# A change to a kernel

A Trainium2 kernel in raw Bass. Each change is traced through the code before it is run; then its result is given, and at the end why.

## The inputs

From the reference program:

~~~python
D_MODEL = 1024
BATCH = 1
SEQ = 512
DEPTH = 1
HEAD_DIM = 64
N_Q_HEADS = D_MODEL // HEAD_DIM
N_KV_HEADS = N_Q_HEADS // 4
D_CONV = D_MODEL
CONV_WIDTH = 3
WINDOW = 128
BLOCK = 128
D_FF = ((8 * D_MODEL // 3 + 127) // 128) * 128
EPS = 1e-6
SPLITS = [D_CONV, D_CONV, D_CONV,
          N_Q_HEADS * HEAD_DIM, N_KV_HEADS * HEAD_DIM, N_KV_HEADS * HEAD_DIM,
          D_MODEL, D_MODEL]
D_IN = sum(SPLITS)
kernel_name = "hybrid_gated_conv_swa_encoder_block"
_drawn_inputs = setup_inputs
def setup_inputs(seed: int = 0) -> dict:
    key = jax.random.key(seed)
    ks = jax.random.split(key, 16)
    nrm = jax.random.normal
    f32 = jnp.float32
    L, D = DEPTH, D_MODEL
    return {
        "x": nrm(ks[0], (BATCH, SEQ, D), f32),
        "c": nrm(ks[1], (BATCH, D), f32),
        "w_ada": nrm(ks[2], (L, D, 6 * D), f32) * (0.5 * D ** -0.5),
        "b_ada": nrm(ks[3], (L, 6 * D), f32) * 0.01,
        "norm1_gain": 1.0 + 0.02 * nrm(ks[4], (L, D), f32),
        "w_in": nrm(ks[5], (L, D, D_IN), f32) * D ** -0.5,
        "conv_w": nrm(ks[6], (L, CONV_WIDTH, D_CONV), f32) * CONV_WIDTH ** -0.5,
        "q_gain": 1.0 + 0.02 * nrm(ks[7], (L, HEAD_DIM), f32),
        "k_gain": 1.0 + 0.02 * nrm(ks[8], (L, HEAD_DIM), f32),
        "sink": 0.5 * nrm(ks[9], (L, N_Q_HEADS), f32),
        "w_o": nrm(ks[10], (L, D, D), f32) * D ** -0.5,
        "norm2_gain": 1.0 + 0.02 * nrm(ks[11], (L, D), f32),
        "w_up": nrm(ks[12], (L, D, 2 * D_FF), f32) * D ** -0.5,
        "ffn_conv_w": nrm(ks[13], (L, CONV_WIDTH, D_FF), f32) * CONV_WIDTH ** -0.5,
        "ffn_conv_b": 0.01 * nrm(ks[14], (L, D_FF), f32),
        "w_down": nrm(ks[15], (L, D_FF, D), f32) * D_FF ** -0.5,
    }
def setup_inputs(seed=0):
    import zlib
    import numpy as np
    out = dict(_drawn_inputs(seed))
    spreads = {}
    factors = {'b_ada': 4.606,
     'norm1_gain': 7.692,
     'q_gain': 200.0,
     'k_gain': 200.0,
     'sink': 8.0,
     'norm2_gain': 64.0,
     'ffn_conv_b': 200.0}
    for name, (base, spread) in spreads.items():
        noise = np.random.default_rng([zlib.crc32(name.encode()), seed]).standard_normal(out[name].shape)
        drawn = base * np.exp(spread * noise) if base else spread * noise
        out[name] = __import__('jax').numpy.asarray(drawn.astype(out[name].dtype))
    for name, factor in factors.items():
        out[name] = (out[name] * factor).astype(out[name].dtype)
    return out
~~~

## The kernel

This version passes the check below. Parts that the changes do not touch are left out, as marked.

~~~python
import concourse.bass as bass
from concourse import mybir
from contextlib import ExitStack
import numpy as np
class Tally:
    def __init__(self, eng, sem):
        self.eng, self.sem, self.n, self.turn = eng, sem, 0, 0
    def enter(self, i, per):
        self.start, self.per, self.turn = self.n, per, i * per
    def leave(self, turns):
        assert self.n - self.start == self.per, (self.n - self.start, self.per)
        self.n, self.turn = self.start + turns * self.per, 0
# ... lines 13 to 15 left out
    def link(self, ins):
        self.inc(ins)
        self.eng.wait_ge(self.sem, self.turn + self.n)
def encoder_block(nc, x, c, w_ada, b_ada, norm1_gain, w_in, conv_w, q_gain, k_gain, sink, w_o,
                  norm2_gain, w_up, ffn_conv_w, ffn_conv_b, w_down, out):
    fp32, f32r = mybir.dt.float32, mybir.dt.float32r
    ALU, ACT, AX = mybir.AluOpType, mybir.ActivationFunctionType, mybir.AxisListType
    MUL, ADD, SUB, MAX = ALU.mult, ALU.add, ALU.subtract, ALU.max
    P = 128
    S, D = x.shape[1], x.shape[2]
    KT = D // P
    NB = S // P
    HD = q_gain.shape[1]
    H = D // HD
    KV = H // 4
    HG = H // KV
    FF = w_down.shape[1]
    FT = FF // P
    PC = 2 * P
    EPS = 1e-6
    BAND = 3 * P
    MASKED = -1e35
    GELU_C, GELU_S = 0.044715, float(np.sqrt(2 / np.pi))
    RS = 1.0 / np.sqrt(HD)
    COL_B, COL_C, COL_U, COL_Q = 0, D, 2 * D, 3 * D
    COL_K = 4 * D
    COL_V = COL_K + KV * HD
    COL_GA = COL_V + KV * HD
# ... lines 44 to 50 left out
    CH = [8, 8, FT - 16]
    P_END = P_DOWN + len(CH) * (D // PC)
    PA_C, PA_B, PA_G1, PA_G2, PA_CW = 0, KT, 7 * KT, 8 * KT, 9 * KT
    PA_QG, PA_KG = 12 * KT, 12 * KT + 1
    ROWS1 = 12 * KT + 2
    PA_FW, PA_FB = ROWS1, ROWS1 + 3 * FT
# ... lines 57 to 62 stand in the diff
    out_v = out[0].rearrange("(b p) n -> p b n", p=P)
    ctx = ExitStack()
    with ctx:
        def sb(name, shape, dt=fp32, into=ctx):
            return into.enter_context(nc.sbuf_tensor(name, shape, dt))
        def sem(name):
            return ctx.enter_context(nc.semaphore(name))
        h_hi = sb("h_hi", [P, KT, S], f32r)
        h_lo = sb("h_lo", [P, KT, S], f32r)
        xT = sb("xT", [P, KT, S])
        w_raw = sb("w_raw", [P, 2, 8, PC])
        w_hi = sb("w_hi", [P, 2, 2, 8, P], f32r)
        w_lo = sb("w_lo", [P, 2, 2, 8, P], f32r)
        par = sb("par", [P, ROWS1 + ROWS2])
        mod = sb("mod", [P, 6 * KT])
        amp = sb("amp", [P, 2, KT])
        c_act = sb("c_act", [P, 2, KT])
        ident = sb("ident", [P, P])
        ones = sb("ones", [P, P])
        sink_b = sb("sink_b", [P, H])
        ndist = sb("ndist", [P, BAND])
        st = sb("st", [P, 8, 16])
        sm = sb("sm", [P, 7, NB, HG])
        a_buf = sb("a_buf", [P, 2, S])
        b_buf = sb("b_buf", [P, 2, S])
        y_buf = sb("y_buf", [P, 2, S])
        pad_f = sb("pad_f", [P, 2 * (S + 2)])
        pad = [pad_f[:, u * (S + 2):(u + 1) * (S + 2)] for u in range(2)]
        start = ExitStack()
        x_nat = sb("x_nat", [P, NB, D], into=start)
# ... lines 93 to 98 stand in the diff
        k_st = sb("k_st", [P, 2, KV, S], f32r, into=mixer)
        v_nat = sb("v_nat", [P, NB, KV * HD], into=mixer)
        q_st = sb("q_st", [P, HG, S], f32r, into=mixer)
        v_hi = sb("v_hi", [P, NB, 2, HD], f32r, into=mixer)
        v_lo = sb("v_lo", [P, NB, 2, HD], f32r, into=mixer)
        bias = sb("bias", [P, HG, BAND], into=mixer)
        prob = sb("prob", [P, 2, HG, BAND], into=mixer)
        pt_hi = sb("pt_hi", [P, 2, HG * P], f32r, into=mixer)
        pt_lo = sb("pt_lo", [P, 2, HG * P], f32r, into=mixer)
        ada = sb("ada", [P, 2, D], into=mixer)
        acc = sb("acc", [P, D], into=mixer)
        mixer.close()
        k_nat = prob[:, 0, :, :].rearrange("p h j -> p (h j)")[:, 0:NB * KV * HD]
        k_sq = prob[:, 1, :, :].rearrange("p h j -> p (h j)")[:, 0:NB * KV * HD]
        k_T = merged[:, 0:2, :]
        channel = ExitStack()
        g_hi = sb("g_hi", [P, FT, S], f32r, into=channel)
        g_lo = sb("g_lo", [P, FT, S], f32r, into=channel)
        channel.close()
        par_rows = w_raw[:, 1, :, :].rearrange("p k n -> p (k n)")
        bank = [ctx.enter_context(nc.psum_tensor(f"bank{i}", [P, S], fp32)) for i in range(8)]
        SC, TB, OB, MB = (2, 3), (4, 5), 6, 7
        par_in, sink_in = sem("par_in"), sem("sink_in")
        c_in = sem("c_in")
        x_in = [sem(f"x_in{b}") for b in range(NB)]
        ada0_in = [sem(f"ada0_in{k}") for k in range(RING)]
# ... lines 125 to 127 left out
        const_done = sem("const_done")
        dist_done = sem("dist_done")
        bias_done = sem("bias_done")
        hi_ready = sem("hi_ready")
        lo_ready = sem("lo_ready")
        units_done = sem("units_done")
        par_t, par_c = sem("par_transposed"), sem("par_copied")
# ... lines 135 to 140 stand in the diff
        var_ready, root_ready = sem("var_ready"), sem("root_ready")
        kn_ready, kt_done, kh_done, kl_done = sem("k_normed"), sem("k_transposed"), sem("k_high"), sem("k_low")
        g_act, g_dve = sem("drained_by_act"), sem("drained_by_dve")
        score_free, t_free, o_free, m_free = sem("score_free"), sem("t_free"), sem("o_free"), sem("m_free")
# ... lines 145 to 158 left out
        act_done, dve_done, pool_done = sem("act_steps"), sem("dve_steps"), sem("pool_steps")
# ... lines 160 to 164 left out
        block = ctx.enter_context(nc.Block())
        @block.sync
        def _(sp):
            def load(i, per, n, src):
# ... lines 169 to 184 stand in the diff
            load(None, 0, 1, wi[:, :, COL_V:COL_V + PC])
            with sp.Fori(1, KV + 1) as g1:
                g = g1 - 1
# ... lines 188 to 194 stand in the diff
                load(None, 0, P_WO + n, wo[:, :, n * PC:(n + 1) * PC])
            with sp.Fori(1, FF // PC + 1) as j1:
                j = j1 - 1
                for n in range(2):
                    load(j, 2, P_UP + n, wu[:, :, bass.ds(j1 * PC + (n * FF - PC), PC)])
            with sp.Fori(1, 3) as i1:
# ... lines 201 to 205 left out
        def _(pool):
            steps = Tally(pool, pool_done)
            def low(i, per, n):
                for u in range(2):
                    pool.wait_ge(hi_ready, at(i, 2 * per, 2 * n + u + 1))
                    pool.tensor_tensor(w_lo[:, n % 2, u], w_raw[:, n % 2, :, u * P:(u + 1) * P],
                                       w_hi[:, n % 2, u], SUB).then_inc(lo_ready, 1)
            steps.link(pool.memset(ident[:, :], 0.0))
            pool.affine_select(out=ident[:, :], in_=ident[:, :], compare_op=ALU.not_equal, fill=1.0, base=0,
                               pattern=[[-1, P]], channel_multiplier=1).then_inc(const_done, 1)
            pool.memset(ones[:, :], 1.0).then_inc(const_done, 1)
            pool.iota(ndist[:, :], pattern=[[-1, BAND]], base=P, channel_multiplier=1,
                      allow_small_or_imprecise_dtypes=True).then_inc(const_done, 1)
            pool.wait_ge(dist_done, 1)
            steps.link(pool.affine_select(out=ndist[:, :], in_=ndist[:, :], compare_op=ALU.is_ge, fill=MASKED,
                                          base=2 * P, pattern=[[-1, BAND]], channel_multiplier=1))
# ... lines 222 to 232 stand in the diff
                    if n == 5:
                        pool.wait_ge(score_free, g * (NB * HG) + (NB * HG + 2))
                    low(g, NM, P_MIX + n + 1)
                    if n == 5:
                        pool.tensor_scalar(bias[:, :, :], bias[:, :, :], 2.0 ** (-8 * HG // H), 1.0,
                                           MUL, MUL).then_inc(bias_done, 1)
            for k in range(KT - 2):
                pool.wait_ge(m_hi, k + 1)
                pool.tensor_tensor(h_lo[:, k, :], merged[:, k, :], h_hi[:, k, :], SUB).then_inc(m_lo, 1)
            for n in range(P_WO + 1, P_UP + 2):
                low(None, 0, n)
            with pool.Fori(0, FF // PC) as j:
                for n in range(2):
                    low(j, 2, P_UP + n + 2)
            for n in range(P_DOWN + 2, P_END):
                low(None, 0, n)
        @block.scalar
        def _(act):
            steps = Tally(act, act_done)
            def high(i, per, n, units=(0, 1)):
                act.wait_ge(w_in_slot[n % 2], at(i, 16 * per // 2, 16 * (n // 2) + 16))
                if n >= 2:
                    act.wait_ge(units_done, at(i, 2 * per, 2 * n - 2))
# ... lines 256 to 276 stand in the diff
                               accum_out=st[:, 0, b:b + 1]).then_inc(x_sq, 1)
            roots = 0
            def root(i, per, n, cols, src, dst):
                act.wait_ge(var_ready, at(i, per, n + 1))
                act.activation(st[:, dst, 0:cols], st[:, src, 0:cols], ACT.Sqrt).then_inc(root_ready, 1)
            root(None, 0, 0, NB, 1, 2)
# ... lines 283 to 295 stand in the diff
            for b in range(NB):
                act.activation(k_nat[:, b * PC:(b + 1) * PC], bank[b][:, 0:PC], ACT.Copy).then_inc(g_act, 1)
            high(None, 0, 2)
            root(None, 0, 1, NB * KV, 1, 2)
            act.wait_ge(units_done, 4)
            act.activation(v_nat[:, 2, :], bank[6][:, 0:PC], ACT.Copy).then_inc(o_free, 1)
            for j in range(KV):
                act.wait_ge(score_free, j // 2 + 1)
                a = (j % 2) * HD
                for o in range(2):
                    act.activation(k_st[o * HD:(o + 1) * HD, 0, j, :], k_T[a:a + HD, j // 2, :],
                                   ACT.Copy).then_inc(kh_done, 1)
            with act.Fori(0, KV) as g:
# ... lines 309 to 311 left out
                def query(u):
                    unit(u)
                    act.wait_ge(mix_free, g * 2 + 2)
                    act.activation(y_buf[:, u, :], bank[u][:, :], ACT.Copy).then_inc(g_act, 1)
                    act.wait_ge(g_act, g * 8 + (NB + u + 1))
                    for o in range(2):
                        r = slice(o * HD, (o + 1) * HD)
                        act.activation(q_st[r, 2 * u + o, :], y_buf[r, u, :], ACT.Copy).then_inc(q_hi, 1)
                def squares(u):
                    act.wait_ge(ssq_done, g * 2 + (u + 1))
                    act.activation(b_buf[:, u, :], bank[TB[u]][:, :], ACT.Square).then_inc(q_sq, 1)
                def conv_c(u):
                    unit(2 + u)
                    act.activation(a_buf[:, u, :], bank[u][:, :], ACT.Copy).then_inc(g_act, 1)
                def exps(b):
                    w = BAND if 0 < b < NB - 1 else 2 * P
                    act.wait_ge(shift_ready, g * NB + (b + 1))
                    for h in range(HG):
                        act.activation(prob[:, b % 2, h, 0:w], prob[:, b % 2, h, 0:w], ACT.Exp,
                                       bias=sm[:, 1, b, h:h + 1], accum_out=sm[:, 3, b, h:h + 1]).then_inc(exp_done, 1)
                    act.activation(sm[:, 4, b, :], sm[:, 2, b, :], ACT.Exp).then_inc(exp_done, 1)
                def turned_high(ts):
                    for t in ts:
                        act.wait_ge(t_done, g * NT + (t + 1))
                        act.activation(pt_hi[:, t % 2, :], bank[TB[t % 2]][:, :], ACT.Copy).then_inc(pt_h, 1)
                def heads_out(b):
                    act.wait_ge(pv_done, g * NB + (b + 1))
                    for o in range(2):
                        r = slice(o * HD, (o + 1) * HD)
                        act.activation(y_buf[r, :, b * P:(b + 1) * P],
                                       bank[OB][r, :].rearrange("p (u o q) -> p u o q", u=2, o=2)[:, :, o, :],
                                       ACT.Copy, scale=0.5).then_inc(o_free, 1)
                def gate(n):
# ... lines 345 to 347 left out
                    act.activation(b_buf[:, n % 2, :], bank[n % 2][:, :], ACT.Tanh, scale=0.5).then_inc(g_act, 1)
# ... lines 349 to 376 left out
                gate(10)
                heads_out(3)
                gate(11)
            act.wait_ge(units_done, 2 * P_WO)
# ... lines 381 to 386 stand in the diff
                    if f in (4, 5):
                        act.wait_ge(b_free, f - 3)
                    else:
                        act.wait_ge(x2_done, f + 1 if f < 4 else f - 1)
                    if f >= 2:
                        act.wait_ge(sum_done, max(f - 2, 1))
                    act.activation(b_buf[:, f % 2, :], xT[:, f, :],
# ... lines 394 to 396 left out
            for f in range(KT):
                act.wait_ge(t2_done, f + 1)
                act.activation(h_hi[:, f, :], a_buf[:, f % 2, :], ACT.Identity,
                               bias=mod[:, 3 * KT + f:3 * KT + f + 1]).then_inc(h2_h, 1)
            with act.Fori(0, FF // PC) as j:
                U = 2 * P_UP
                for u in range(2):
                    act.wait_ge(units_done, j * 4 + (U + u + 1))
                    act.activation(pad[u][:, 1:S + 1], bank[2 + u][:, :], ACT.Copy).then_inc(a_free, 1)
                high(j, 2, P_UP + 2)
                for u in range(2):
                    act.wait_ge(conv_done, j * 2 + (u + 1))
                    act.activation(b_buf[:, u, :], a_buf[:, u, :], ACT.Square).then_inc(f_sq, 1)
                for u in range(2):
                    act.wait_ge(z_done, j * 2 + (u + 1))
                    act.activation(b_buf[:, u, :], b_buf[:, u, :], ACT.Tanh,
                                   scale=GELU_C * GELU_S).then_inc(f_th, 1)
                high(j, 2, P_UP + 3)
            def store(q):
# ... lines 416 to 418 left out
                for u in range(2):
                    act.wait_ge(yt_done, 2 * q + u + 1)
                    act.activation(stage[:, :, u * P:(u + 1) * P],
                                   bank[4 + 2 * (q % 2) + u][:, :].rearrange("p (b n) -> p b n", b=NB),
                                   ACT.Copy).then_inc(a_free, 1)
                act.wait_ge(a_free, 2 + 2 * FF // PC + 2 * q + 2)
                act.dma_start(out_v[:, :, q * PC:(q + 1) * PC], stage).then_inc(out_dma[q % 2], 16)
            stages = [b_buf[:, :, :].rearrange("p u s -> p (u s)").rearrange("p (b n) -> p b n", b=NB),
# ... lines 427 to 440 left out
        def _(pe):
# ... lines 442 to 445 left out
            pe.wait_ge(const_done, 1)
            pe.wait_ge(c_in, 16)
            pe.transpose(bank[5][:, 0:KT], par_rows[0:KT, 0:P], ident[0:KT, 0:KT]).then_inc(c_t, 1)
            for b in range(NB):
                pe.wait_ge(x_in[b], 16)
            for m in range(KT):
                if m >= 4:
                    pe.wait_ge(xt_out, m - 3)
                for b in range(NB):
                    mm = pe.transpose(bank[m % 4][:, b * P:(b + 1) * P], x_nat[:, b, m * P:(m + 1) * P], ident[:, :])
                mm.then_inc(xt_done, 1)
                if m == 3:
# ... lines 458 to 473 stand in the diff
                    for b in range(NB):
                        dst = bank[4 * n + b][:, 0:PC].rearrange("p (u n) -> p u n", u=2)
                        t = slice(b * P, (b + 1) * P)
                        mm = three(dst, h_hi[:, k, t], h_lo[:, k, t], w_hi[:, n, :, k, :], w_lo[:, n, :, k, :],
# ... lines 478 to 488 stand in the diff
            pe.wait_ge(kn_ready, 1)
            for f in range(2):
                for b in range(NB):
                    mm = pe.transpose(bank[SC[f]][:, b * P:(b + 1) * P],
                                      k_nat[:, b * PC + f * P:b * PC + (f + 1) * P], ident[:, :])
                mm.then_inc(kt_done, 1)
            with pe.Fori(0, KV) as g:
                def unit_waits(n):
                    pe.wait_ge(lo_ready, g * (2 * NM) + (2 * P_MIX + n + 1))
# ... lines 498 to 501 left out
                def unit_half(n, a):
                    s, u = (n // 2) % 2, n % 2
                    for k in range(4 * a, 4 * a + 4):
                        mm = three(bank[u][:, :], w_hi[:, s, u, k, :], w_lo[:, s, u, k, :],
                                   h_hi[:, k, :], h_lo[:, k, :], k == 0, k == KT - 1)
                    if a:
                        mm.then_inc(units_done, 1)
                def query_turn(u):
                    pe.wait_ge(g_act, g * 8 + (NB + u + 1))
                    pe.wait_ge(t_free, g * NT + 2)
                    for b in range(NB):
                        mm = pe.transpose(bank[TB[u]][:, b * P:(b + 1) * P], y_buf[:, u, b * P:(b + 1) * P],
                                          ident[:, :])
                    mm.then_inc(ssq_done, 1)
                def scores(b, hs):
                    j0, j1 = max(b - 1, 0) * P, min(b + 2, NB) * P
                    for h in hs:
# ... lines 519 to 521 left out
                        for p in range(2):
                            mm = pe.matmul(dst, q_st[:, h, b * P:(b + 1) * P],
                                           k_st[:, p, bass.ds(g, 1), j0:j1].rearrange("p a n -> p (a n)"),
                                           start=(p == 0), stop=(p == 1))
                        mm.then_inc(s_done, 1)
                def turn(b, i):
# ... lines 528 to 530 left out
                    for h in range(HG):
                        mm = pe.transpose(bank[TB[t % 2]][:, h * P:(h + 1) * P],
                                          prob[:, b % 2, h, i * P:(i + 1) * P], ident[:, :])
                    mm.then_inc(t_done, 1)
                def values(b, i):
# ... lines 536 to 539 left out
                        pe.wait_ge(o_free, g * (2 * NB) + (2 * b + 1))
                    kb = max(b - 1, 0) + i
                    last = i == len(TS[b]) - 1
                    mm = three(bank[OB][:, :], v_hi[:, kb], v_lo[:, kb], pt_hi[:, t % 2, :], pt_lo[:, t % 2, :],
                               i == 0, last)
# ... lines 545 to 551 stand in the diff
                                          acc[:, (a * HT + f) * P:(a * HT + f + 1) * P], ident[:, :])
                    mm.then_inc(mod_done, 1)
                for slot in range(4 * NM):
                    if slot in (3, 5):
                        query_turn((slot - 3) // 2)
# ... lines 557 to 578 left out
            def tile_k(n, u, k, dst, rhs, k_off, first, last):
                return three(bank[dst][:, :], w_hi[:, n % 2, u, k, :], w_lo[:, n % 2, u, k, :],
                             rhs[0][:, k_off + k, :], rhs[1][:, k_off + k, :], first, last)
            def arriving(i, per, n, banks, rhs, arrival):
                pe.wait_ge(lo_ready, at(i, 2 * per, 2 * n + 2))
                for k in range(KT):
                    pe.wait_ge(*arrival(k))
                    for u in range(2):
                        mm = tile_k(n, u, k, banks[u], rhs, 0, k == 0, k == KT - 1)
                        if k == KT - 1:
                            mm.then_inc(units_done, 1)
            def pair(i, per, n, banks, rhs, kn=8, k_off=0, first=True, last=True):
                for u in range(2):
                    pe.wait_ge(lo_ready, at(i, 2 * per, 2 * n + u + 1))
                    for k in range(kn):
                        mm = tile_k(n, u, k, banks[u], rhs, k_off, first and k == 0, last and k == kn - 1)
                    mm.then_inc(units_done, 1)
# ... lines 596 to 601 left out
            for b in range(NB):
                mm = pe.transpose(bank[0][:, b * P:(b + 1) * P], y_buf[:, 0, b * P:(b + 1) * P], ident[:, :])
            mm.then_inc(ss_done, 1)
            pe.wait_ge(diag_done, NB)
            pe.matmul(bank[1][:, :], ones[:, :], y_buf[:, 1, :], start=True, stop=True).then_inc(r_done, 1)
# ... lines 607 to 611 left out
            with pe.Fori(0, 2) as i:
                def turn_out(q):
                    for u in range(2):
                        pe.wait_ge(ffn_tiles, i * 4 + (FT + 2 * q + u + 1))
                        pe.wait_ge(a_free, i * 4 + (2 + FT - 2 + 2 * q))
                        for b in range(NB):
                            mm = pe.transpose(bank[4 + 2 * q + u][:, b * P:(b + 1) * P],
                                              (a_buf, y_buf)[q][:, u, b * P:(b + 1) * P], ident[:, :])
                        mm.then_inc(yt_done, 1)
                for q in range(2):
                    for cc in range(3):
                        if cc == 0:
                            pe.wait_ge(ffn_tiles, i * 4 + (FT - 2 + 2 * q))
                        if cc == 2:
                            pe.wait_ge(ffn_tiles, FT)
# ... lines 627 to 632 left out
        def _(dve):
            steps = Tally(dve, dve_done)
            def rsqrt(i, per, n, cols, ss, scale, dst, fold=1.0):
                v, s, r, t = (st[:, m, 0:cols] for m in (1, 2, 3, 4))
                dve.tensor_scalar(v, ss, scale, EPS, MUL, ADD).then_inc(var_ready, 1)
                dve.wait_ge(root_ready, at(i, per, n + 1))
                steps.link(dve.reciprocal(r, s))
                steps.link(dve.tensor_tensor(t, r, r, MUL))
                steps.link(dve.tensor_tensor(t, t, v, MUL))
                steps.link(dve.tensor_scalar(t, t, -0.5 * fold, 1.5 * fold, MUL, ADD))
                steps.link(dve.tensor_tensor(dst, r, t, MUL))
            for u in range(2):
                dve.memset(pad_f[:, u * (S + 2):(u + 1) * (S + 2)], 0.0).then_inc(mix_free, 1)
            dve.wait_ge(const_done, 3)
            steps.link(dve.tensor_scalar(a_buf[:, 0, 0:BAND], ndist[:, :], -1.0, None, MUL))
            dve.tensor_tensor(ndist[:, :], ndist[:, :], a_buf[:, 0, 0:BAND], ALU.min).then_inc(dist_done, 1)
            dve.wait_ge(c_th, 1)
            steps.link(dve.scalar_tensor_tensor(c_act[:, 0, :], c_act[:, 1, :], 1.0, bank[5][:, 0:KT], ADD, MUL))
            steps.link(dve.tensor_scalar(c_act[:, 0, :], c_act[:, 0, :], 0.5, None, MUL))
            dve.wait_ge(x_sq, NB)
            rsqrt(None, 0, 0, NB, st[:, 0, 0:NB], 1.0 / D, st[:, 5, 0:NB])
            for b in range(NB):
                dve.tensor_scalar(y_buf[:, 1, b * P:(b + 1) * P], ident[:, :], st[:, 5, b:b + 1], None,
                                  MUL).then_inc(xd_done, 1)
            def gemv0(n):
                a, k = n // KT, n % KT
                dve.wait_ge(ada0_in[n % RING], 16 * (n // RING) + 16)
# ... lines 660 to 666 stand in the diff
            def normed(k):
                dve.wait_ge(xt_out, k + 1)
                dve.wait_ge(xr_done, 1)
                steps.inc(dve.tensor_tensor(hT[:, k, :], xT[:, k, :], bank[4][:, :], MUL))
# ... lines 671 to 708 stand in the diff
            rsqrt(None, 0, 1, NB * KV, st[:, 0, 0:NB * KV], 1.0 / HD, st[:, 6, :])
            dve.tensor_tensor(k_nat.rearrange("p (a d) -> p a d", d=HD), k_nat.rearrange("p (a d) -> p a d", d=HD),
                              st[:, 6, :].unsqueeze(2).to_broadcast([P, NB * KV, HD]), MUL).then_inc(kn_ready, 1)
            dve.wait_ge(units_done, 4)
            for b, done in ((0, t_free), (1, t_free), (3, m_free)):
                dve.tensor_copy(v_nat[:, b, :], bank[4 + b][:, 0:PC]).then_inc(done, 1)
            for f in range(2):
                dve.wait_ge(kt_done, f + 1)
                dve.tensor_scalar(k_T[:, f, :], bank[SC[f]][:, :], par[:, PA_KG:PA_KG + 1], par[:, PA_QG:PA_QG + 1],
                                  MUL, MUL).then_inc(score_free, 1)
            dve.wait_ge(score_free, 2)
            for j in range(KV):
                a = (j % 2) * HD
                dve.wait_ge(kh_done, 2 * j + 2)
                for o in range(2):
                    dve.tensor_tensor(k_st[o * HD:(o + 1) * HD, 1, j, :], k_T[a:a + HD, j // 2, :],
                                      k_st[a:a + HD, 0, j, :], SUB).then_inc(kl_done, 1)
# ... lines 726 to 729 left out
            dve.wait_ge(sink_in, 16)
            with dve.Fori(0, KV) as g:
                steps.enter(g, STEPS)
                def gemv(k):
                    dve.wait_ge(ada_in[k % 2], g * (8 * KT) + (16 * (k // 2) + 16))
# ... lines 735 to 741 stand in the diff
                def stage_values():
                    v = v_nat[:, :, bass.ds(g * HD, HD)]
                    for o in range(2):
                        steps.inc(dve.tensor_scalar(v_hi[:, :, o, :], v, 1.0, None, MUL))
                    dve.wait_ge(dve_done, steps.turn + steps.n)
                    for o in range(2):
                        dve.tensor_tensor(v_lo[:, :, o, :], v, v_hi[:, :, o, :], SUB).then_inc(v_staged, 1)
                def query_low(u):
                    dve.wait_ge(q_hi, g * HG + (2 * u + 2))
                    for o in range(2):
                        r, w = slice(o * HD, (o + 1) * HD), slice((1 - o) * HD, (2 - o) * HD)
                        dve.tensor_tensor(q_st[w, 2 * u + o, :], y_buf[r, u, :], q_st[r, 2 * u + o, :],
                                          SUB).then_inc(q_lo, 1)
                def query_sums(u):
                    dve.wait_ge(q_sq, g * 2 + (u + 1))
                    steps.link(dve.tensor_reduce(st[:, 0, :].rearrange("p (b h) -> p b h", b=NB)[:, :, 2 * u:2 * u + 2],
                                                 b_buf[:, u, :].rearrange("p (b h d) -> p b h d", b=NB, h=2),
                                                 AX.X, ADD))
                def query_norm():
                    rsqrt(g, 1, 2, NB * HG, st[:, 0, :], 1.0 / HD, sm[:, 6, :, :].rearrange("p b h -> p (b h)"), RS)
                def ada_sums(a):
                    dve.wait_ge(mod_done, g * 2 + (4 + a + 1))
                    dve.tensor_reduce(st[:, 7, a * HT:(a + 1) * HT],
                                      bank[MB][:, :].rearrange("p (f n) -> p f n", n=P), AX.X, ADD).then_inc(m_free, 1)
                def take(b, hs):
                    w = P * len(TS[b])
                    c0 = P if b == 0 else 0
                    for h in hs:
# ... lines 770 to 772 left out
                        dve.scalar_tensor_tensor(prob[:, b % 2, h, 0:w], bank[SC[h % 2]][:, 0:w], sm[:, 6, b, h:h + 1],
                                                 bias[:, h, c0:c0 + w], MUL, ADD).then_inc(score_free, 1)
                def shift(b):
                    w = P * len(TS[b])
                    dve.wait_ge(score_free, g * (NB * HG) + (b * HG + HG + 2))
                    steps.link(dve.tensor_reduce(sm[:, 0, b, :], prob[:, b % 2, :, 0:w], AX.X, MAX))
                    steps.link(dve.tensor_tensor(sm[:, 0, b, :], sm[:, 0, b, :], sink_b[:, bass.ds(g * HG, HG)], MAX))
                    steps.link(dve.tensor_scalar(sm[:, 1, b, :], sm[:, 0, b, :], -1.0, None, MUL))
                    dve.tensor_tensor(sm[:, 2, b, :], sm[:, 1, b, :], sink_b[:, bass.ds(g * HG, HG)],
                                      ADD).then_inc(shift_ready, 1)
                def normalise(b):
                    w = P * len(TS[b])
                    dve.wait_ge(exp_done, g * (NB * (HG + 1)) + (b + 1) * (HG + 1))
                    steps.link(dve.tensor_tensor(sm[:, 5, b, :], sm[:, 3, b, :], sm[:, 4, b, :], ADD))
                    steps.link(dve.reciprocal(sm[:, 5, b, :], sm[:, 5, b, :]))
# ... lines 788 to 790 left out
                def turned_low(ts):
                    for t in ts:
                        dve.wait_ge(pt_h, g * NT + (t + 1))
                        dve.tensor_tensor(pt_lo[:, t % 2, :], bank[TB[t % 2]][:, :], pt_hi[:, t % 2, :],
                                          SUB).then_inc(t_free, 1)
# ... lines 796 to 799 left out
                def taps(u):
                    def w(tap):
                        return par[:, bass.ds(g * 2 + (PA_CW + tap * KT + u), 1)]
                    dve.wait_ge(g_dve, g * 4 + (u + 1))
                    steps.link(dve.tensor_scalar(a_buf[:, u, :], pad[u][:, 0:S], w(0), None, MUL))
                    for tap in (1, 2):
                        steps.link(dve.scalar_tensor_tensor(a_buf[:, u, :], pad[u][:, tap:tap + S], w(tap),
                                                            a_buf[:, u, :], MUL, ADD))
# ... lines 808 to 811 left out
                def gate_a(u):
                    dve.wait_ge(g_dve, g * 4 + (u + 3))
                    dve.wait_ge(g_act, g * 8 + (NB + 5 + u))
                    dve.scalar_tensor_tensor(a_buf[:, u, :], b_buf[:, u, :], 1.0, a_buf[:, u, :],
                                             ADD, MUL).then_inc(ma_done, 1)
                def merge(u):
                    dve.wait_ge(g_act, g * 8 + (NB + 7 + u))
                    dve.wait_ge(ma_done, g * 2 + (u + 1))
                    steps.link(dve.scalar_tensor_tensor(b_buf[:, u, :], b_buf[:, u, :], 1.0, y_buf[:, u, :], ADD, MUL))
                    dve.tensor_tensor(merged[:, bass.ds(g * 2 + u, 1), :].rearrange("p a n -> p (a n)"),
                                      b_buf[:, u, :], a_buf[:, u, :], ADD).then_inc(mix_free, 1)
# ... lines 823 to 868 left out
                steps.link(dve.tensor_tensor(mod[:, bass.ds(g * KT + 2 * KT, KT)], st[:, 7, 0:KT],
                                             par[:, bass.ds(g * KT + (PA_B + 2 * KT), KT)], ADD))
# ... lines 871 to 874 left out
            steps.link(dve.scalar_tensor_tensor(amp[:, 1, :], mod[:, 4 * KT:5 * KT], 1.0, par[:, PA_G2:PA_G2 + KT],
                                                ADD, MUL))
            for k in range(KT - 2, KT):
                dve.wait_ge(m_hi, k + 1)
                dve.tensor_tensor(h_lo[:, k, :], merged[:, k, :], h_hi[:, k, :], SUB).then_inc(m_lo_dve, 1)
            for f in range(KT):
                dve.wait_ge(units_done, 2 * P_WO + f + 1)
                dve.scalar_tensor_tensor(xT[:, f, :], bank[f][:, :], mod[:, 2 * KT + f:2 * KT + f + 1], xT[:, f, :],
                                         MUL, ADD).then_inc(b_free if f in (4, 5) else x2_done, 1)
                if f >= 1:
# ... lines 885 to 889 left out
                    square_add(dve, g_, sum_done, y_buf, b_buf, ADD)
            dve.wait_ge(x2_sq, KT - 2)
            square_add(dve, KT - 1, sum_done, y_buf, b_buf, ADD)
            dve.wait_ge(ss_done, 1)
            steps.link(dve.tensor_reduce(st[:, 0, 0:NB], bank[0][:, :].rearrange("p (b n) -> p b n", n=P), AX.X, ADD))
            rsqrt(None, 0, 2 + KV, NB, st[:, 0, 0:NB], 1.0 / D, st[:, 5, 0:NB])
# ... lines 896 to 899 left out
            def h2_low(f):
                dve.wait_ge(h2_h, f + 1)
                dve.scalar_tensor_tensor(h_lo[:, f, :], a_buf[:, f % 2, :], mod[:, 3 * KT + f:3 * KT + f + 1],
                                         h_hi[:, f, :], ADD, SUB).then_inc(h2_ready, 1)
# ... lines 904 to 911 left out
            with dve.Fori(0, FF // PC) as j:
                steps.enter(j, STEPS_UP)
                for u in range(2):
# ... lines 915 to 920 left out
                    dve.scalar_tensor_tensor(a_buf[:, u, :], pad[u][:, 2:S + 2], w(PA_FW + 2 * FT), a_buf[:, u, :],
                                             MUL, ADD).then_inc(conv_done, 1)
                for u in range(2):
                    dve.wait_ge(f_sq, j * 2 + (u + 1))
                    dve.scalar_tensor_tensor(b_buf[:, u, :], b_buf[:, u, :], 1.0 / GELU_C, a_buf[:, u, :],
                                             ADD, MUL).then_inc(z_done, 1)
# ... lines 927 to 933 left out
                for u in range(2):
# ... lines 935 to 938 left out
                    dve.tensor_tensor(lo, y_buf[:, u, :], hi, SUB).then_inc(ffn_tiles, 1)
                steps.leave(FF // PC)
            with dve.Fori(0, 2) as i:
                for q in range(2):
                    for u in range(2):
                        f = 2 * q + u
                        dve.wait_ge(units_done, i * 12 + (2 * P_DOWN + 6 * q + 4 + u + 1))
                        dve.scalar_tensor_tensor((a_buf, y_buf)[q][:, u, :], bank[2 * q + u][:, :],
                                                 mod[:, bass.ds(i * 4 + (5 * KT + f), 1)],
                                                 xT[:, bass.ds(i * 4 + f, 1), :].rearrange("p a n -> p (a n)"),
                                                 MUL, ADD).then_inc(ffn_tiles, 1)
def square_add(dve, f, sum_done, y_buf, b_buf, ADD):
    if f == 0:
        return
    if f == 1:
        ins = dve.tensor_tensor(y_buf[:, 0, :], b_buf[:, 0, :], b_buf[:, 1, :], ADD)
    else:
        dve.wait_ge(sum_done, f - 1)
        ins = dve.tensor_tensor(y_buf[:, 0, :], y_buf[:, 0, :], b_buf[:, f % 2, :], ADD)
# ... lines 958 to 976 left out
~~~

## The check

Each version is built for the chip and then run in the instruction-level simulator with its race detector on. The run must end, and the outputs must be finite and agree with the reference within bounds. A version can fail by a data race, a semaphore race, a deadlock, NaN or inf, wrong values, a read of memory that it has not written, or a refusal by the build. The simulator fills memory that was never written with NaN and refuses most reads of bytes that still belong to an earlier tile. The race detector takes semaphore waits and drains, with what follows from them, as order. Queue order serves between TensorE's matmuls and transposes, except in the row-tile case below; on another engine it does not order a compute instruction's write after an earlier compute instruction's read, whatever the distance. It also counts as data races, when nothing orders them, two engines on one PSUM bank and 32-partition quadrant, reads included; two matmuls from different row tiles of one tiling mode into one bank and quadrant; and two Pool instructions in which different Q7 cores both read or both write the same 16 partitions, the cores being counted from each operand's start partition. A wait on an engine's compute instruction covers its earlier compute instructions. Most reads of SBUF or PSUM bytes last written under another tensor's name are refused, padding included.

## Change 1, to the kernel above

~~~diff
--- before.py
+++ after.py
@@ -57,6 +57,10 @@
     ROWS2 = 4 * FT
     HT = KT // 2
     RING = 8
+    PE_CHUNKS = [[1, 3, 5, 7], [1, 3]]
+    PE_ADA = [a * KT + k for a in range(2) for k in PE_CHUNKS[a]]
+    DVE_ADA = [n for n in range(2 * KT) if n not in PE_ADA]
+    G0 = len(DVE_ADA)
     def k_rows(w):
         return w[0].rearrange("(k p) n -> p k n", p=P)
     wi, wo, wu, wd = k_rows(w_in), k_rows(w_o), k_rows(w_up), k_rows(w_down)
@@ -93,6 +97,7 @@
         hT = sb("hT", [P, KT, S], into=start)
         ada0 = sb("ada0", [P, RING, 2, D // 2], into=start)
         acc0 = sb("acc0", [P, 2, 2, D // 2], into=start)
+        c_b = sb("c_b", [P, HT, P], into=start)
         start.close()
         mixer = ExitStack()
         merged = sb("merged", [P, KT, S], into=mixer)
@@ -135,6 +140,7 @@
         c_t, c_th = sem("c_transposed"), sem("c_tanh")
         x_sq = sem("x_squared")
         xd_done, xr_done = sem("x_diag"), sem("x_rstd_spread")
+        cb_done, pe_ada, mod_read, amp_done = sem("c_spread"), sem("ada_used_by_pe"), sem("mod_read"), sem("amp_done")
         xt_done, xt_out = sem("x_transposed"), sem("xt_copied")
         gemv_done, mod_done = sem("gemv_done"), sem("mod_summed")
         h_f, h_h, h_ready = sem("h_float"), sem("h_high"), sem("h_ready")
@@ -169,16 +175,35 @@
                 if n >= 2:
                     sp.wait_ge(lo_ready, at(i, 2 * per, 2 * n - 2))
                 sp.dma_start(w_raw[:, n % 2, 0:src.shape[1], :], src).then_inc(w_in_slot[n % 2], 16)
+            def parameters():
+                rows = KT
+                for src, n in ((b_ada, 6 * KT), (norm1_gain, KT), (norm2_gain, KT), (conv_w[0], 3 * KT)):
+                    sp.dma_start(par_rows[rows:rows + n, 0:P],
+                                 src.rearrange("a (f p) -> (a f) p", p=P)).then_inc(par_in, 16)
+                    rows += n
+                for r, src in enumerate((q_gain, k_gain)):
+                    for a in range(2):
+                        sp.dma_start(par_rows[rows + r:rows + r + 1, a * HD:(a + 1) * HD], src).then_inc(par_in, 16)
+                sp.dma_start(par_rows[0:3 * FT, P:2 * P],
+                             ffn_conv_w[0].rearrange("a (f p) -> (a f) p", p=P)).then_inc(par_in, 16)
+                sp.dma_start(par_rows[3 * FT:4 * FT, P:2 * P],
+                             ffn_conv_b.rearrange("a (f p) -> (a f) p", p=P)).then_inc(par_in, 16)
+                sp.dma_start(sink_b[:, :], sink.to_broadcast([P, H])).then_inc(sink_in, 16)
             sp.dma_start(par_rows[0:KT, 0:P], c.rearrange("a (f p) -> (a f) p", p=P)).then_inc(c_in, 16)
             for b in range(NB):
                 sp.dma_start(x_nat[:, b, :], x[0, b * P:(b + 1) * P, :]).then_inc(x_in[b], 16)
             for n in range(2 * KT):
                 a, k = n // KT, n % KT
-                if n >= RING:
-                    sp.wait_ge(gemv_done, n - RING + 1)
+                m = n - RING
+                if m in PE_ADA:
+                    sp.wait_ge(pe_ada, PE_ADA.index(m) + 1)
+                elif m >= 0:
+                    sp.wait_ge(gemv_done, DVE_ADA.index(m) + 1)
                 sp.dma_start(ada0[:, n % RING],
                              w_ada[0, k * P:(k + 1) * P, 0:2 * D].rearrange("p (s n) -> p s n", s=2)[
                                  :, :, a * (D // 2):(a + 1) * (D // 2)]).then_inc(ada0_in[n % RING], 16)
+                if n == 3:
+                    parameters()
                 if n == 5:
                     load(None, 0, 0, wi[:, :, COL_K:COL_K + PC])
             sp.wait_ge(par_t, 2)
@@ -188,7 +213,7 @@
                 for n in range(NM):
                     load(g, NM, P_MIX + n, wi[:, :, bass.ds(g1 * PC + (MIX[n] - PC), PC)])
                     for k in ([], [], [0, 1, 2, 3], [4, 5, 6], [7], [])[n]:
-                        sp.wait_ge(gemv_done, g * KT + (2 * KT + k - 1))
+                        sp.wait_ge(gemv_done, g * KT + (G0 + k - 1))
                         sp.dma_start(ada[:, k % 2, :],
                                      w_ada[0, k * P:(k + 1) * P, bass.ds(g1 * D + D, D)]).then_inc(ada_in[k % 2], 16)
             for n in range(D // PC):
@@ -222,11 +247,11 @@
             steps.link(pool.affine_select(out=ndist[:, :], in_=ndist[:, :], compare_op=ALU.is_ge, fill=MASKED,
                                           base=0, pattern=[[1, BAND]], channel_multiplier=-1))
             low(None, 0, 0)
-            low(None, 0, 1)
             pool.wait_ge(h_ready, KT)
             for h in range(HG):
                 slope = float(np.float32(2.0 ** (-8.0 * (h + 1) / H)))
                 pool.tensor_scalar(bias[:, h, :], ndist[:, :], slope, 1.0, MUL, MUL).then_inc(bias_done, 1)
+            pool.wait_ge(lo_ready, 4)
             low(None, 0, 2)
             with pool.Fori(0, KV) as g:
                 for n in range(NM):
@@ -256,21 +281,12 @@
                 for u in units:
                     act.activation(w_hi[:, n % 2, u], w_raw[:, n % 2, :, u * P:(u + 1) * P],
                                    ACT.Copy).then_inc(hi_ready, 1)
-            rows = KT
-            for src, n in ((b_ada, 6 * KT), (norm1_gain, KT), (norm2_gain, KT), (conv_w[0], 3 * KT)):
-                act.dma_start(par_rows[rows:rows + n, 0:P],
-                              src.rearrange("a (f p) -> (a f) p", p=P)).then_inc(par_in, 16)
-                rows += n
-            for r, src in enumerate((q_gain, k_gain)):
-                for a in range(2):
-                    act.dma_start(par_rows[rows + r:rows + r + 1, a * HD:(a + 1) * HD], src).then_inc(par_in, 16)
-            act.dma_start(par_rows[0:3 * FT, P:2 * P],
-                          ffn_conv_w[0].rearrange("a (f p) -> (a f) p", p=P)).then_inc(par_in, 16)
-            act.dma_start(par_rows[3 * FT:4 * FT, P:2 * P],
-                          ffn_conv_b.rearrange("a (f p) -> (a f) p", p=P)).then_inc(par_in, 16)
-            act.dma_start(sink_b[:, :], sink.to_broadcast([P, H])).then_inc(sink_in, 16)
             act.wait_ge(c_t, 1)
             act.activation(c_act[:, 1, :], bank[5][:, 0:KT], ACT.Tanh, scale=0.5).then_inc(c_th, 1)
+            def table_of_roots():
+                act.activation(st[:, 7, 0:1], ones[:, 0:1], ACT.Sqrt)
+            act.wait_ge(const_done, 2)
+            table_of_roots()
             for b in range(NB):
                 act.wait_ge(x_in[b], 16)
                 act.activation(hT[:, 2 * b:2 * b + 2, :].rearrange("p k n -> p (k n)"), x_nat[:, b, :], ACT.Square,
@@ -283,13 +299,21 @@
             for m in range(KT):
                 act.wait_ge(xt_done, m + 1)
                 act.activation(xT[:, m, :], bank[m % 4][:, :], ACT.Copy).then_inc(xt_out, 1)
+            act.wait_ge(par_t, 2)
             for t, (r0, n) in enumerate(((0, ROWS1), (ROWS1, ROWS2))):
-                act.wait_ge(par_t, t + 1)
-                act.activation(par[:, r0:r0 + n], bank[6 + t][:, 0:n], ACT.Copy).then_inc(par_c, 1)
+                act.activation(par[:, r0:r0 + n], bank[5][:, (t + 1) * P:(t + 1) * P + n], ACT.Copy).then_inc(par_c, 1)
             high(None, 0, 0)
-            for k in range(KT):
+            def h_high(k):
                 act.wait_ge(h_f, k + 1)
                 act.activation(h_hi[:, k, :], hT[:, k, :], ACT.Copy).then_inc(h_h, 1)
+            for a in range(2):
+                act.wait_ge(amp_done, a + 1)
+                for k in range(a * HT, (a + 1) * HT):
+                    act.activation(hT[:, k, :], hT[:, k, :], ACT.Identity, bias=mod[:, k:k + 1],
+                                   scale=amp[:, 0, k:k + 1]).then_inc(h_f, 1)
+                    if k > a * HT:
+                        h_high(k - 1)
+                h_high((a + 1) * HT - 1)
             high(None, 0, 1)
             act.wait_ge(units_done, 2)
             act.wait_ge(h_ready, KT)
@@ -381,6 +405,7 @@
             for k in range(KT):
                 act.wait_ge(mix_free, k + 3)
                 act.activation(h_hi[:, k, :], merged[:, k, :], ACT.Copy).then_inc(m_hi, 1)
+            table_of_roots()
             for n in range(D // PC):
                 high(None, 0, P_WO + n + 1)
                 for f in (2 * n, 2 * n + 1):
@@ -458,16 +483,27 @@
                     pe.wait_ge(const_done, 2)
                     pe.wait_ge(xd_done, NB)
                     pe.matmul(bank[4][:, :], ones[:, :], y_buf[:, 1, :], start=True, stop=True).then_inc(xr_done, 1)
+            def ada_product(n):
+                a, k = n // KT, n % KT
+                pe.wait_ge(ada0_in[n % RING], 16 * (n // RING) + 16)
+                for s in range(2):
+                    mm = pe.matmul(bank[6 + s][:, :], c_b[:, k // 2, :], ada0[:, n % RING, s, :],
+                                   start=(k == PE_CHUNKS[a][0]), stop=False)
+                mm.then_inc(pe_ada, 1)
+            def mod_totals(a):
+                pe.wait_ge(gemv_done, sum(n < (a + 1) * KT for n in DVE_ADA))
+                for s in range(2):
+                    pe.matmul(bank[6 + s][:, :], ones[:, :], acc0[:, a, s, :], start=False,
+                              stop=True).then_inc(mod_done, 1)
+            pe.wait_ge(cb_done, HT)
+            for n in PE_ADA[:2]:
+                ada_product(n)
             pe.wait_ge(par_in, 16 * 10)
             for t, n in enumerate((ROWS1, ROWS2)):
-                pe.transpose(bank[6 + t][:, 0:n], par_rows[0:n, t * P:(t + 1) * P], ident[0:n, 0:n]).then_inc(par_t, 1)
-            def mod_turn(a):
-                pe.wait_ge(gemv_done, (a + 1) * KT)
-                for s in range(2):
-                    for f in range(HT):
-                        mm = pe.transpose(bank[6 + s][:, f * P:(f + 1) * P], acc0[:, a, s, f * P:(f + 1) * P],
-                                          ident[:, :])
-                    mm.then_inc(mod_done, 1)
+                pe.transpose(bank[5][:, (t + 1) * P:(t + 1) * P + n], par_rows[0:n, t * P:(t + 1) * P],
+                             ident[0:n, 0:n]).then_inc(par_t, 1)
+            for n in PE_ADA[2:4]:
+                ada_product(n)
             def token_major(n, ks):
                 for k in ks:
                     pe.wait_ge(h_ready, k + 1)
@@ -478,11 +514,13 @@
                                    k == 0, k == KT - 1)
                         if k == KT - 1 and b >= 2:
                             mm.then_inc(units_done, 1)
-            pe.wait_ge(par_c, 2)
-            mod_turn(0)
+            mod_totals(0)
+            pe.wait_ge(mod_read, 2)
+            for n in PE_ADA[4:]:
+                ada_product(n)
             pe.wait_ge(lo_ready, 2)
             token_major(0, range(HT))
-            mod_turn(1)
+            mod_totals(1)
             token_major(0, range(HT, KT))
             pe.wait_ge(lo_ready, 4)
             token_major(1, range(KT))
@@ -545,7 +583,7 @@
                     if last:
                         mm.then_inc(pv_done, 1)
                 def ada_turn(a):
-                    pe.wait_ge(gemv_done, g * KT + 3 * KT)
+                    pe.wait_ge(gemv_done, g * KT + (G0 + KT))
                     pe.wait_ge(m_free, g * 2 + (a + 1))
                     for f in range(HT):
                         mm = pe.transpose(bank[MB][:, f * P:(f + 1) * P],
@@ -660,7 +698,7 @@
                 if k == 0:
                     ins = dve.tensor_scalar(acc0[:, a], ada0[:, n % RING], c_act[:, 0, 0:1], None, MUL)
                 else:
-                    dve.wait_ge(gemv_done, n)
+                    dve.wait_ge(gemv_done, DVE_ADA.index(n))
                     ins = dve.scalar_tensor_tensor(acc0[:, a], ada0[:, n % RING], c_act[:, 0, k:k + 1], acc0[:, a],
                                                    MUL, ADD)
                 ins.then_inc(gemv_done, 1)
@@ -671,38 +709,45 @@
             def mods(a):
                 for s in range(2):
                     dve.wait_ge(mod_done, 2 * a + s + 1)
+                    dve.tensor_tensor(b_buf[:, s, :].rearrange("p (f n) -> p f n", n=P),
+                                      bank[6 + s][:, :].rearrange("p (f n) -> p f n", n=P),
+                                      ident[:, :].unsqueeze(1).to_broadcast([P, HT, P]), MUL).then_inc(mod_read, 1)
+                for s in range(2):
+                    dve.wait_ge(mod_read, 2 * a + s + 1)
                     steps.inc(dve.tensor_reduce(mod[:, s * KT + a * HT:s * KT + (a + 1) * HT],
-                                                bank[6 + s][:, :].rearrange("p (f n) -> p f n", n=P), AX.X, ADD))
+                                                b_buf[:, s, :].rearrange("p (f n) -> p f n", n=P), AX.X, ADD))
                 dve.wait_ge(dve_done, steps.n)
                 m2, b2 = (t.rearrange("p (s k) -> p s k", s=2)[:, :, a * HT:(a + 1) * HT]
                           for t in (mod[:, 0:2 * KT], par[:, PA_B:PA_B + 2 * KT]))
                 dve.wait_ge(par_c, 2)
                 steps.link(dve.tensor_tensor(m2, m2, b2, ADD))
-                steps.link(dve.scalar_tensor_tensor(amp[:, 0, a * HT:(a + 1) * HT],
-                                                    mod[:, KT + a * HT:KT + (a + 1) * HT], 1.0,
-                                                    par[:, PA_G1 + a * HT:PA_G1 + (a + 1) * HT], ADD, MUL))
+                dve.scalar_tensor_tensor(amp[:, 0, a * HT:(a + 1) * HT], mod[:, KT + a * HT:KT + (a + 1) * HT], 1.0,
+                                         par[:, PA_G1 + a * HT:PA_G1 + (a + 1) * HT], ADD, MUL).then_inc(amp_done, 1)
             def h_low(k):
                 dve.wait_ge(h_h, k + 1)
                 dve.tensor_tensor(h_lo[:, k, :], hT[:, k, :], h_hi[:, k, :], SUB).then_inc(h_ready, 1)
-            def modulate(a):
-                for k in range(a * HT, (a + 1) * HT):
-                    dve.tensor_scalar(hT[:, k, :], hT[:, k, :], amp[:, 0, k:k + 1], mod[:, k:k + 1],
-                                      MUL, ADD).then_inc(h_f, 1)
-                    if k > a * HT:
-                        h_low(k - 1)
-                h_low((a + 1) * HT - 1)
-            for n in range(KT):
+            for k in range(HT):
+                dve.tensor_scalar(c_b[:, k, :], ones[:, :], c_act[:, 0, 2 * k + 1:2 * k + 2], None,
+                                  MUL).then_inc(cb_done, 1)
+            for n in DVE_ADA[:HT]:
                 gemv0(n)
-                if n >= HT:
-                    normed(n - HT)
+                normed(n)
+                normed(n + 1)
+            dve.wait_ge(dve_done, steps.n)
             mods(0)
-            modulate(0)
-            for n in range(KT, 2 * KT):
+            for n in DVE_ADA[HT:HT + 2]:
                 gemv0(n)
-                if n < KT + HT:
-                    normed(n - HT)
+            for k in range(HT):
+                h_low(k)
+            for n in DVE_ADA[HT + 2:]:
+                gemv0(n)
             mods(1)
-            modulate(1)
+            for k in range(HT, KT):
+                h_low(k)
+            for u in range(2):
+                dve.wait_ge(hi_ready, 2 + u + 1)
+                dve.tensor_tensor(w_lo[:, 1, u], w_raw[:, 1, :, u * P:(u + 1) * P], w_hi[:, 1, u],
+                                  SUB).then_inc(lo_ready, 1)
             dve.wait_ge(g_act, NB)
             steps.link(dve.tensor_tensor(k_sq, k_nat, k_nat, MUL))
             steps.link(dve.tensor_reduce(st[:, 0, :], k_sq.rearrange("p (a d) -> p a d", d=HD), AX.X, ADD))
@@ -735,7 +780,7 @@
                     if k == 0:
                         ins = dve.tensor_scalar(acc[:, :], ada[:, 0, :], c_act[:, 0, 0:1], None, MUL)
                     else:
-                        dve.wait_ge(gemv_done, g * KT + (2 * KT + k))
+                        dve.wait_ge(gemv_done, g * KT + (G0 + k))
                         ins = dve.scalar_tensor_tensor(acc[:, :], ada[:, k % 2, :], c_act[:, 0, k:k + 1], acc[:, :],
                                                        MUL, ADD)
                     ins.then_inc(gemv_done, 1)
~~~

### Trace

1. Hunks in order.
- H1: constants. PE_ADA = [1,3,5,7,9,11], DVE_ADA = [0,2,4,6,8,10,12,13,14,15], G0 = 10.
- H2: new `c_b` [P,4,128] fp32 in the `start` scope, whose bytes are shared with the `mixer` tensors.
- H3: semaphores `cb_done`, `pe_ada`, `mod_read`, `amp_done`.
- H4: parameter DMAs move to SP after ada0 load n=3; ring reuse waits on `pe_ada` or `gemv_done`.
- H5, H12, H15: later `gemv_done` constants change from 2*KT to G0.
- H6: Pool drops `low(None,0,1)` and gains `wait_ge(lo_ready, 4)`.
- H7: ACT loses the DMAs and gains `table_of_roots`, which writes `st[:, 7, 0:1]`.
- H8: ACT copies `par` from bank[5]; modulation of `hT` moves to ACT.
- H9: second `table_of_roots()` before the W_O loop.
- H10, H11: PE gains `ada_product` and `mod_totals` in banks 6 and 7; parameter transposes go to bank[5].
- H13: `gemv0` wait is reindexed.
- H14: `mods` goes through `b_buf`; `c_b` is filled; DVE does the low split of unit 1.

2. Ring (H4, H13). Loads n=8..15 wait on m=0..7: m=0 gemv_done≥1, m=1 pe_ada≥1, m=2 gemv_done≥2, m=7 pe_ada≥4. Each is the reader of slot m. For n<8, m is negative and no wait is issued. In `gemv0`, n=2 waits 1, n=10 waits 5, n=15 waits 9, each the preceding DVE product. n=8 has k=0 and starts `acc0[:,1]`. The total is 10 = G0. `mod_totals` waits 4 for a=0 and 10 for a=1. The old 2*KT+k becomes G0+k and 3*KT becomes G0+KT, which shifts all three places by the same 6.

3. Deadlock? SP's n=9 needs pe_ada≥1, which needs `cb_done`≥4; DVE gives that after `rsqrt` 0 and before any `gemv0`. n=13 needs pe_ada≥3, which follows `par_in`≥160; ten DMAs (4+4+2) were issued at n=3. PE after `mod_totals(0)` waits `mod_read`≥2, given by `mods(0)` before its `par_c` wait. `token_major(0, 0..3)` needs `h_ready`≤4, and DVE's `h_low(0..3)` comes before `mods(1)`, which alone needs `mod_totals(1)`. DVE's last block waits `hi_ready`≥3, from `high(None,0,1)` after `h_high(7)`. No cycle appears.

4. Accumulation in banks 6 and 7. For a=0, k=1 has start set, k=3,5,7 and the `ones` matmul accumulate. The bank[5] transposes between them clear bits only in their own bank, as the Trainium skill, "PSUM — Partial Sum Buffer", states for the zero region. For a=1, n=9 restarts both banks after `mod_read`≥2. `token_major(0,…)` writes `bank[4*n+b]` = banks 0 to 3 only. Each partition then holds the full column totals; the product with `ident` and the reduce give `mod[p, f]` = total[f*128+p], as the old transpose and reduce did. `c_b[:, k//2]` holds `c_act[:,0,k]` for odd k. Values agree.

5. `token_major(1,…)` writes banks 4 to 7, and banks 6 and 7 are read by `mods(1)`. At k=4 of `token_major(0, range(HT,KT))` PE waits `h_ready`≥5, raised by DVE after those reads. Bank[5] is read by ACT's `par` copies, which precede `h_high(0)`; `h_ready` follows from `h_h`. Both orders hold.

6. Bank[5] at the start. DVE reads `bank[5][:, 0:KT]` when it forms `c_act[:,0,:]`, and ACT reads it for the tanh. PE's new transposes follow `pe.wait_ge(cb_done, HT)`, a later DVE instruction that itself follows `c_th`. ROWS1 = 98 gives columns 128..226 and ROWS2 = 88 gives 256..344, inside 512. ACT now waits `par_t`≥2 before either read, so PE and ACT never share the bank.

7. `c_b` reads `ones`: DVE waited `const_done`≥3. It reads `c_act` after a `steps.link`. Its bytes are reused by a mixer tensor, `pt_lo`, which DVE writes after its own wait for `mod_done`≥4 and so after the last `ada_product`. Growth is 2 KiB in `start`; the total cannot be formed because `merged` and the other scopes are partly set by lines outside the diff.

8. `b_buf` in `mods`. `mods(1)` rewrites what `mods(0)`'s reduces read; `dve.wait_ge(dve_done, steps.n)` sits between them. The reduces wait on `mod_read`. Closed by those two lines.

9. `hT` on ACT. `normed` runs for n, n+1 over [0,2,4,6], which covers 0..7, all before `amp_done` 1. ACT writes `hT[:,k]` in place, `h_high(k)` waits `h_f`≥k+1, `h_low(k)` waits `h_h`≥k+1. ACT reads `mod[:,0:4]` and `amp[:,0,0:4]` while `mods(1)` writes columns 4..7 and 12..15, which are disjoint.

10. `lo_ready` now has two producers. Counts 1 and 2 come from Pool's `low(None,0,0)`, 3 and 4 from DVE. Can DVE's increment land before Pool's? DVE waits `hi_ready`≥3, and `high(None,0,1)` has n<2, so no `units_done` wait. But DVE earlier waited `mod_done`≥3 from `mod_totals(1)`, which PE issues after `pe.wait_ge(lo_ready, 2)`. Pool's next increments follow `pool.wait_ge(lo_ready, 4)`. The order is fixed. DVE's read of `w_raw[:,1]` is covered by `hi_ready`, which follows the `w_in_slot[1]` wait.

11. First `table_of_roots`. It waits `const_done`≥2 for `ones` and writes `st[:, 7, 0:1]` with no increment. The next writer is DVE's `ada_sums`, behind waits on later ACT instructions such as `x_sq`. Ordered.

12. Second `table_of_roots`. It writes `st[:, 7, 0:1]` again. DVE touches that byte in every trip: `ada_sums(0)` writes `st[:, 7, 0:HT]`, and `tensor_tensor(mod[...], st[:, 7, 0:KT], par[...], ADD)` reads it near the end of the loop body. In trip g=3, what orders ACT's write after that read? ACT's last waits are `units_done`≥2*P_WO and `mix_free`≥k+3 up to 10. `mix_free` holds 2 from the memsets plus 2 per trip, so 10 is `merge(1)` of g=3. The write is ordered only if DVE's read precedes `merge(1)`.

13. The printed order puts the definition of `merge` before left-out lines 823 to 868, then the `mod` add at 869, then four left-out lines (871 to 874) before the code after the loop. Whether the calls `merge(0)` and `merge(1)` stand before or after line 869 is not printed. The `units_done` wait gives nothing: those units are PE's, and the reduce and add of `st[:,7]` feed no `units_done` increment. If `merge(1)` is called before line 869, the read increments only `dve_done`, which ACT never waits on, and ACT's write races with it. If `merge(1)` is in lines 871 to 874, the `mix_free` wait covers the read.

14. After that write, `st[:,7]` has no further printed access, and the `rsqrt` calls use rows 0 to 6.

15. Weighing. Counts, deadlock, values, bank sharing and the two-producer `lo_ready` all close on printed lines. The riskiest new access is the second write of `st[:, 7, 0:1]`. No printed line shows it unordered; the line that would close it is `act.wait_ge(mix_free, k + 3)` at k=7. `merge` depends on `gate(10)` and `gate(11)`, the last ACT steps of a trip, which favours its calls standing at the very end of the DVE body, after the `mod` add. The forecast is a pass, with a data race on `st` as the main alternative.

Verdict before the run: it passes the check (chance of passing: 57 in 100).

### Result

The version passed the check.

## Why change 1 passed

A near version failed with a data race:

~~~text
PsumBankConflict: PSUM bank conflict (core 0): Activation READ(bank5) and the earlier PE WRITE(bank5) both use PSUM bank 5, partitions 0-31, and nothing orders them: the earlier instruction is PE instruction #40 and engine Activation is only synchronized with PE instructions through #39.
Prior Instruction I-1055 :  PE Matmult out=[dt.float32@bank5_set+256:[[512, 128], [1, 88]]] in=[dt.float32@ident_set:[[128, 88], [1, 88]], dt.float32@w_raw_set+2176:[[4096, 88], [1, 128]]] start_tensor_calc=True stop_tensor_calc=True is_transpose=True tile_size=(128, 128) tile_position=(0, 0)  update:S[par_transposed]++1
[cut]
~~~

From that version to this one:

~~~diff
--- before.py
+++ after.py
@@ -186,7 +186,7 @@
                         sp.dma_start(par_rows[rows + r:rows + r + 1, a * HD:(a + 1) * HD], src).then_inc(par_in, 16)
                 sp.dma_start(par_rows[0:3 * FT, P:2 * P],
-                              ffn_conv_w[0].rearrange("a (f p) -> (a f) p", p=P)).then_inc(par_in, 16)
+                             ffn_conv_w[0].rearrange("a (f p) -> (a f) p", p=P)).then_inc(par_in, 16)
                 sp.dma_start(par_rows[3 * FT:4 * FT, P:2 * P],
-                              ffn_conv_b.rearrange("a (f p) -> (a f) p", p=P)).then_inc(par_in, 16)
+                             ffn_conv_b.rearrange("a (f p) -> (a f) p", p=P)).then_inc(par_in, 16)
                 sp.dma_start(sink_b[:, :], sink.to_broadcast([P, H])).then_inc(sink_in, 16)
             sp.dma_start(par_rows[0:KT, 0:P], c.rearrange("a (f p) -> (a f) p", p=P)).then_inc(c_in, 16)
@@ -300,6 +300,6 @@
                 act.wait_ge(xt_done, m + 1)
                 act.activation(xT[:, m, :], bank[m % 4][:, :], ACT.Copy).then_inc(xt_out, 1)
+            act.wait_ge(par_t, 2)
             for t, (r0, n) in enumerate(((0, ROWS1), (ROWS1, ROWS2))):
-                act.wait_ge(par_t, t + 1)
                 act.activation(par[:, r0:r0 + n], bank[5][:, (t + 1) * P:(t + 1) * P + n], ACT.Copy).then_inc(par_c, 1)
             high(None, 0, 0)
~~~

The change holds because ScalarE's copies into `par` now wait for both parameter transposes. Both write `bank[5]`, at columns 128 to 225 (`ROWS1` = 98) and 256 to 343 (`ROWS2` = 88). `act.wait_ge(par_t, 2)` stands before the loop, so neither copy starts until the second transpose is complete.

The near version kept `act.wait_ge(par_t, t + 1)` inside the loop. Its message names I-1055, a transpose to `bank5_set+256` with 88 columns that increments `par_transposed`: this is `t` = 1. ScalarE was synchronized only through PE instruction #39, one short of #40. The message is cut before naming the reader, but the code fixes it as the `t` = 0 copy, released at `par_t` ≥ 1: the `t` = 1 copy waited for `par_t` ≥ 2, and the tanh read of `bank[5]` comes before both transposes through `c_th` and `cb_done`.

The deciding rule comes from the check and the message: two engines on one bank and quadrant must be ordered, whatever the columns. The Trainium skill, "PSUM — Partial Sum Buffer", agrees: a TensorE write against a ScalarE read there raises `PSUM_COLLISION` and can return wrong data, even on disjoint columns. No chip run was made (not run).

The per-`t` wait also stood in the original passing kernel. There the transposes went to `bank[6 + t]`, so each copy had a bank of its own.

The trace in hindsight. Step 6 decided it: "ACT now waits `par_t`≥2 before either read". Step 15 ranked the second `st[:, 7, 0:1]` write as riskier.

Step 13 overstates: "The `units_done` wait gives nothing". The reduce in `ada_sums(0)` increments `m_free` to `g * 2 + 2`, which PE awaits in `ada_turn(1)`; whether a unit follows is left out. Its "ACT never waits on" `dve_done` can be checked on printed lines only.

Steps 12, 13 and 15 rested on left-out lines, and 15 guessed where `merge` is called. The pass shows the detector found that write ordered, not which wait orders it. Step 7 is wrong that the space total cannot be formed: every shape is printed, `merged` included. Per partition `start` grows to 74 KiB, below `mixer` (86 KiB) and `channel` (88 KiB). The counts in steps 2, 3 and 12 recount correctly; in step 6 the ends 226 and 344 are one past the last columns written, 225 and 343.

To carry over. When a change packs PE outputs that had separate PSUM banks into different columns of one bank, check that each reader on another engine is ordered with every PE write into that bank and quadrant, as by its own wait or by PE's wait for it, not only with the write of its own columns.
